# A change to a kernel

A Trainium2 kernel in Tile for eight cores. Each change is traced through the code before it is run; then its result is given, and at the end why.

## The inputs

From the reference program:

~~~python
D_MODEL = 1024
BATCH = 1
SEQ = 256
DEPTH = 2
GRID_W = 64
CTX_LEN = 256
N_MIXERS = 2
D_FF = 4 * D_MODEL
CONV_WIDTH = 31
CONV_DIM = D_MODEL
MLSTM_INNER = 2 * D_MODEL
MLSTM_HEADS = 4
MLSTM_HEAD_DIM = MLSTM_INNER // MLSTM_HEADS
QKV_CONV_WIDTH = 5
CHUNK = 128
N_A = (DEPTH + 1) // 2
N_B = DEPTH // 2
ALPHA = (2 * DEPTH) ** 0.25
BETA = (8 * DEPTH) ** -0.25
LN_EPS = 1e-5
kernel_name = 'hybrid_conformer_mlstm_dit_block'
_drawn_inputs = setup_float32
def setup_float32(seed: int = 0) -> dict:
    key = jax.random.key(0)
    ks = iter(jax.random.split(key, 48))
    def nrm(shape, scale):
        return jax.random.normal(next(ks), shape, jnp.float32) * scale
    D, E, H = D_MODEL, MLSTM_INNER, MLSTM_HEADS
    i_bias = nrm((N_B, 2, H), 0.1)
    f_bias = jnp.linspace(3.0, 6.0, H)[None, None, :] + nrm((N_B, 2, H), 0.1)
    b_gate = jnp.concatenate([i_bias[:, 0], f_bias[:, 0], i_bias[:, 1], f_bias[:, 1]], axis=-1)
    return {
        'x': nrm((BATCH, SEQ, D), 1.0),
        'c': nrm((BATCH, D), 1.0),
        'ctx': nrm((BATCH, CTX_LEN, D), 1.0),
        'c_ctx': nrm((D,), 1.0),
        'ada_w': nrm((DEPTH, D, 6 * D), 0.5 * D ** -0.5),
        'ada_b': nrm((DEPTH, 6 * D), 0.02),
        'ln1_g': 1.0 + nrm((DEPTH, D), 0.05),
        'ln1_b': nrm((DEPTH, D), 0.02),
        'ln2_g': 1.0 + nrm((DEPTH, D), 0.05),
        'ln2_b': nrm((DEPTH, D), 0.02),
        'mlp_w1': nrm((DEPTH, D, D_FF), D ** -0.5),
        'mlp_w2': nrm((DEPTH, D_FF, D), BETA * D_FF ** -0.5),
        'conv_w_pw1': nrm((N_A, D, 2 * CONV_DIM), D ** -0.5),
        'conv_b_pw1': nrm((N_A, 2 * CONV_DIM), 0.02),
        'conv_w_dw': nrm((N_A, CONV_WIDTH, CONV_DIM), CONV_WIDTH ** -0.5),
        'conv_b_dw': nrm((N_A, CONV_DIM), 0.02),
        'conv_ln_g': 1.0 + nrm((N_A, CONV_DIM), 0.05),
        'conv_ln_b': nrm((N_A, CONV_DIM), 0.02),
        'conv_w_pw2': nrm((N_A, CONV_DIM, D), BETA * CONV_DIM ** -0.5),
        'conv_b_pw2': nrm((N_A, D), 0.02),
        'ml_w_up': nrm((N_B, D, 2 * E), D ** -0.5),
        'ml_w_conv': nrm((N_B, QKV_CONV_WIDTH, E), QKV_CONV_WIDTH ** -0.5),
        'ml_b_conv': nrm((N_B, E), 0.02),
        'ml_w_q': nrm((N_B, E, E), E ** -0.5),
        'ml_w_k': nrm((N_B, E, E), E ** -0.5),
        'ml_w_v': nrm((N_B, E, E), E ** -0.5),
        'ml_w_gate': nrm((N_B, 3 * E, 4 * H), (3 * E) ** -0.5),
        'ml_b_gate': b_gate,
        'ml_w_o': nrm((N_B, E, 2 * E), E ** -0.5),
        'ml_b_o': nrm((N_B, 2 * E), 0.02),
        'ml_gn_g': 1.0 + nrm((N_B, E), 0.05),
        'ml_skip': 1.0 + nrm((N_B, E), 0.05),
        'ml_w_down': nrm((N_B, E, D), BETA * E ** -0.5),
    }
def setup_float32(seed=0):
    import zlib
    import numpy as np
    out = dict(_drawn_inputs(seed))
    spreads = {}
    factors = {'ada_b': 3.146,
     'conv_b_pw1': 8.0,
     'conv_b_dw': 8.0,
     'conv_ln_g': 8.0,
     'conv_ln_b': 22.548,
     'conv_b_pw2': 8.0,
     'ml_b_conv': 8.0,
     'ml_b_o': 25.839,
     'ml_gn_g': 28.757,
     'ml_skip': 27.235}
    for name, (base, spread) in spreads.items():
        noise = np.random.default_rng([zlib.crc32(name.encode()), seed]).standard_normal(out[name].shape)
        drawn = base * np.exp(spread * noise) if base else spread * noise
        out[name] = __import__('jax').numpy.asarray(drawn.astype(out[name].dtype))
    for name, factor in factors.items():
        out[name] = (out[name] * factor).astype(out[name].dtype)
    return out
def setup_inputs():
    return {k: jnp.asarray(v).astype(jnp.bfloat16) for k, v in setup_float32(0).items()}
~~~

## The kernel

This version passes the check below. Parts that the changes do not touch are left out, as marked.

~~~python
import ml_dtypes
import numpy as np
from concourse import bass, mybir
from concourse.libnrt import (
    TRN2_NUM_CORES_PER_NODE,
    PhysicalAddress,
    get_dma_mask_from_physical,
    logical_to_physical_core_id,
)
ALL = ("core_a", "core_b", "hbm")
GROUPS = [list(range(8))]
BF = mybir.dt.bfloat16
F32 = mybir.dt.float32
OP = mybir.AluOpType
AF = mybir.ActivationFunctionType
AX = mybir.AxisListType
ALPHA = 4.0 ** 0.25
EPS = 1e-5
T = 32
OUT = ((0, 16), (16, 48), (48, 88), (88, 128))
HALVES = ((0, 4), (4, 8))
THIRDS = ((0, 2), (2, 5), (5, 8))
def piece(buf, a, b):
    flat = buf[:].rearrange("p q r c -> p (q r c)")
    return flat[:, 256 * a:256 * b].rearrange("p (r c) -> p r c", r=8)
ADD, MUL, SUB, MAX, MIN = OP.add, OP.mult, OP.subtract, OP.max, OP.min
def input_shard_spec():
    return {
        "c": (None, ALL),
        "c_ctx": (ALL,),
        "ada_w": (None, ALL, None),
        "mlp_w1": (None, None, ALL),
        "mlp_w2": (None, ALL, None),
# ... lines 34 to 44 left out
def kernel(tc, ins, outs):
    with (
        tc.sbuf_pool(name="sb", bufs=1) as sb,
        tc.psum_pool(name="ps", bufs=8) as pp,
    ):
        Kernel(tc, ins, outs, sb, pp).run()
class Kernel:
    def __init__(self, tc, ins, outs, sb, pp):
        self.tc, self.nc, self.ins, self.outs, self.sb, self.pp = tc, tc.nc, ins, outs, sb, pp
        self.flip = 0
        self.gate = None
    def t(self, name, shape, dt=BF, tag=None, bufs=1):
        if tag is None:
            return self.sb.tile(shape, dt, name=name)
        return self.sb.tile(shape, dt, name=name, tag=tag, bufs=bufs)
    def psum(self, dt=F32):
        return self.pp.tile([128, 512 if dt == F32 else 1024], dt, name="ps")
    def load(self, out, in_, eng=None):
        ld = (eng or self.nc.sync).dma_start(out=out, in_=in_)
        if self.gate is not None:
            self.tc.add_manual_dep(
                ld.ins,
                self.gate.name,
                mybir.DependencyInfo(mybir.DependencyClass.Sync, mybir.DependencyReason.DATA),
                reason="bulk load yields the DMA queues to the exchange",
            )
        return ld
    def after_send(self):
        self.gate = self.last_src
    def evac(self, out, in_):
        self.flip ^= 1
        if self.flip:
            self.nc.scalar.copy(out=out, in_=in_)
        else:
            self.nc.vector.tensor_copy(out=out, in_=in_)
    def tt(self, out, a, b, op, eng=None):
        (eng or self.nc.vector).tensor_tensor(out=out, in0=a, in1=b, op=op)
    def send(self, out, in_, join=None, **pattern):
# ... lines 83 to 91 left out
        self.last_src = mk.ins
        if join is None:
            self.cc.wait_inc(sem, inc, acquire=[out])
        elif join[0] is None:
            join[0] = (sem, inc, out)
        else:
            self.cc.wait_inc(sem, inc + join[0][1], acquire=[join[0][2], out])
    def gather(self, out, in_, join=None):
        self.send(out, in_, join, repeat="R p f -> S p R f")
    def a2a(self, out, in_, join=None):
        self.send(out, in_, join, rearrange="R p S f -> S p R f")
    def run(self):
        t = self.t
        self.ar = [t(f"ar{i}", [128, 8, n], F32) for i, n in enumerate((32, 64))] * 2
        self.cr = [t(f"cr{s}", [128, 8, T]) for s in range(2)]
        ug0, ug1 = [t(f"ug0{s}", [128, 2, 8, 128]) for s in range(2)], [t(f"ug1{s}", [128, 2, 8, 128], tag=f"ug1{s}") for s in range(2)]
        prr = [t(f"prr{s}", [128, 2, 8, 128]) for s in range(2)]
        self.ug = [ug0, ug1, [None, ug0[1]]]
        self.prr = [prr, [None, prr[1]], [None, prr[0]]]
        self.og = ug0[0][:].rearrange("p a r c -> p (a r c)").rearrange("p (r f) -> p r f", r=8)
        self.xmg = [t(f"xmg{s}", [128, 2, 8, 256]) for s in range(2)]
        self.xcg = [t(f"xcg{s}", [128, 2, 8, 256]) for s in range(2)]
        self.mr = [t(f"mr{s}", [128, 8, T]) for s in range(3)]
        self.gr = t("gr", [128, 8, 16], F32)
        self.sr = t("sr", [128, 1024])
        self.st7r = t("st7r", [128, 9, 4], F32)
        shared = [*self.mr, *self.ar[0:2], *self.cr, *ug0, *ug1, *prr, *self.xmg, *self.xcg, self.gr, self.sr, self.st7r]
        self.sent = self.mark = 0
        self.marks = t("marks", [128, 64])
        with self.tc.collective(replica_groups=GROUPS, shared_outs=[b[:] for b in shared], sems=48) as cc:
            self.cc = cc
            E = mybir.EngineType
            with self.tc.manual_schedule(engines={E.PE, E.DVE, E.Activation, E.Pool}):
                self.body()
    def body(self):
        nc, t, ins = self.nc, self.t, self.ins
        V, S, P, PE = nc.vector, nc.scalar, nc.gpsimd, nc.tensor
# ... lines 129 to 132 left out
        sel[0:4] = np.tile(np.eye(4), (1, 32))
        blk = np.kron(np.eye(32), np.ones((4, 4))) / 1024
        mean = np.ones((128, 128)) / 1024
        consts = np.concatenate([eye, eye[:, ::-1], le, le.T, blk, mean, sel], axis=1).astype(ml_dtypes.bfloat16)
        pair = (np.kron(np.eye(4), np.ones((2, 2))) / 512).astype(np.float32)
        ctab = nc.inline_tensor(consts, name="own_consts")
# ... lines 139 to 147 left out
        cv = t("cv", [128, 2])
        awa, awb = [t("awa0", [128, 2048], tag="wd")], [t("awb0", [128, 4096], tag="wq")]
        xf = [t(f"xf{s}", [128, 2, 1024], tag="k4", bufs=3) for s in range(2)]
        xsrc = (ins["ctx"][0], ins["x"][0])
        self.load(awa[0][:, 0:1536], ins["ada_w"][0][:, 0:1536])
        self.load(cv[:, 0:1], ins["c_ctx"][:].rearrange("(p o) -> p o", o=1), S)
        self.load(cv[:, 1:2], ins["c"][0].rearrange("(p o) -> p o", o=1))
        self.load(awa[0][:, 1536:2048], ins["ada_w"][0][:, 1536:2048])
        cb = t("cb", [128, 7, 128])
        rA, rB, rC, rL = [t(f"r{n}", [128, 128]) for n in "ABCL"]
# ... lines 158 to 168 left out
        S.activation(out=sil[:], in_=cv[:], func=AF.Silu)
        wp1 = t("wp1", [128, 8, 2, 128], tag="wp1")
        def load_wp1(h):
            self.load(wp1[:, :, h], ins["conv_w_pw1"][0].rearrange("(k p) (h c) -> p k h c", p=128, h=2)[:, :, h, bass.ds(pid * 128, 128)])
        for z in (self.gw[1], *self.mr):
            P.memset(z[:], 0.0)
        for c, e in ((0, 0.0), (2, EPS)):
            P.memset(self.st7r[:, 8, c:c + 2], e)
        eps = t("eps", [128, 1], F32)
        V.memset(eps[:], EPS)
        self.eps = eps
        self.pw = [t(f"pw{i}", [128, 1], F32) for i in range(3)]
        for c, e in zip(self.pw, (-0.5, 0.5, -1.0)):
            V.memset(c[:], e)
        self.cc4 = [t(f"cc{i}", [T, 4], F32) for i in range(3)]
        for c in self.cc4:
            V.memset(c[:], 0.0)
        self.oneb = t("oneb", [128, 1])
        V.memset(self.oneb[:], 1.0)
        pA, pB, pC, pL = [t(f"p{n}", [128, 128], F32) for n in "ABCL"]
        def params(dst, src, n, copy=V.tensor_copy):
            ps = self.psum(BF)
            PE.transpose(ps[:, 0:n], src[0:n], ident[0:n, 0:n])
            copy(out=dst[:, 0:n], in_=ps[:, 0:n])
        av = [t(f"av{l}", [128, 48, 2], F32) for l in range(2)]
        def ada(l, m0, m1, i):
            n = (m1 - m0) * 2
            ps = self.psum()
            for m in range(m0, m1):
                PE.matmul(ps[:, 2 * (m - m0):2 * (m - m0) + 2], (awa[l][:, m * 128:(m + 1) * 128] if m < 16 else awb[l][:, (m - 16) * 128:(m - 15) * 128]), sil[:], start=True, stop=True)
            snd = t(f"as{i}", [128, n], F32)
            self.early = V.tensor_copy(out=snd[:], in_=ps[:, 0:n]).ins
            self.gather(self.ar[i][:], snd[:])
        def ada_sum(l, m0, m1, i, part=3):
            o = av[l][:, m0:m1]
            if part & 1:
                V.tensor_reduce(out=o, in_=self.ar[i][:].rearrange("p r (m c) -> p m c r", c=2), op=ADD, axis=AX.X)
            if part & 2:
                self.tt(o, o, (pA, pB)[l][:, m0:m1].unsqueeze(2).to_broadcast([128, m1 - m0, 2]), ADD)
        def two(ap):
            return ap.unsqueeze(2).to_broadcast([128, 8, 2])
        ada(0, 0, 16, 0)
        self.ident, self.warmer = one[:], self.gw[0][:]
        self.warm(3)
        self.ident, self.warmer = ident, awa[0][:, 0:512]
        ps = self.psum(BF)
        PE.transpose(ps[:, 0:79], rA[0:79], ident[0:79, 0:79])
        V.tensor_copy(out=pA[:, 0:48], in_=ps[:, 0:48])
        V.tensor_scalar_mul(out=pA[:, 48:79], in0=ps[:, 48:79], scalar1=0.5)
        dg = t("dg", [128, 31, 128], tag="wv")
        order = [15] + [j for j in range(31) if j != 15]
        def build_dg(eng, n0, n1):
            for j in order[n0:n1]:
                w = pA[:, 48 + j:49 + j]
                if eng is S:
                    S.activation(out=dg[:, j], in_=ident, func=AF.Copy, scale=w)
                else:
                    eng.tensor_scalar_mul(out=dg[:, j], in0=ident, scalar1=w)
        build_dg(S, 0, 3)
        build_dg(P, 3, 8)
        sc1 = t("sc1", [128, 8, 2], F32)
        ada_sum(0, 0, 16, 0)
        V.tensor_scalar_add(out=sc1[:], in0=av[0][:, 8:16], scalar1=1.0)
        self.gate = self.early
        load_wp1(1)
        load_wp1(0)
        for a in (512, 0):
            self.load(xf[1][:, :, a:a + 512], xsrc[1].rearrange("(a p) d -> p a d", p=128)[:, :, a:a + 512])
        self.load(cb[:, 5], ctab[:, 640:768])
        self.load(awb[0][:], ins["ada_w"][0][:, 2048:6144])
        wp2 = t("wp2", [128, 8, 1024], tag="big")
        vp2 = ins["conv_w_pw2"][0].rearrange("(k p) d -> p k d", p=128)
        xo = t("xo", [64, 1024], tag="Vx")
        for s in range(2):
            self.load(xo[s * T:s * T + T], xsrc[s][bass.ds(pid * T, T), :])
        for i, n in enumerate(("conv_ln_g", "conv_ln_b", "conv_b_pw2")):
            self.load(rL[8 * i:8 * i + 8], vec(ins[n][:]))
        self.load(wp2[:, 0:3], vp2[:, 0:3])
        self.load(rB[0:48], vec(ins["ada_b"][1:2]))
        for i, n in enumerate(("ln1_g", "ln1_b", "ln2_g", "ln2_b")):
            self.load(rB[48 + 16 * i:64 + 16 * i], vec(ins[n][:]))
        cf = t("cf", [128, 5, 128], F32)
        self.onek = cb[:, 5]
        later = cb[:, 0:4].rearrange("p a b -> p (a b)")
        self.cf = cf
        def turn(s):
            ps = [self.psum(BF) for _ in range(4)]
            for k in (4, 5, 6, 7, 0, 1, 2, 3):
                for a in range(2):
                    PE.transpose(ps[k // 2][:, (k % 2) * 256 + a * 128:(k % 2) * 256 + (a + 1) * 128], xf[s][:, a, k * 128:(k + 1) * 128], ident)
            return ps
        def pw1(s, px):
            u = t(f"u{s}", [128, 8, 256], tag="k4", bufs=3)
            for k in (4, 6, 0, 7, 1, 5, 2, 3):
# ... lines 263 to 297 left out
            def edge(j):
                d = j - 15
                return max(0, -d), L - max(0, d), d, pA[:, 48 + j:49 + j]
            def side_tap(j):
                a, b, d, w = edge(j)
                V.scalar_tensor_tensor(out=av_[:, :, a:b], in0=gv[:, :, a + d:b + d], scalar=w, in1=av_[:, :, a:b], op0=MUL, op1=ADD)
            def pool_taps(js):
                views = []
                for i, j in enumerate(js):
                    a, b, d, w = edge(j)
                    views.append((a, b, taps[i // 2][:, i % 2].rearrange("p (r l) -> p r l", l=L)[:, :, a:b]))
                    if s:
                        S.activation(out=views[-1][2], in_=gv[:, :, a + d:b + d], func=AF.Copy, scale=w)
                    else:
                        P.tensor_scalar_mul(out=views[-1][2], in0=gv[:, :, a + d:b + d], scalar1=w)
                for a, b, tv in views:
                    P.tensor_tensor(out=av_[:, :, a:b], in0=av_[:, :, a:b], in1=tv, op=ADD)
# ... lines 315 to 331 left out
            self.tt(cf_, pc[:, 0:256], acc[:], ADD)
            self.a2a(self.cr[s][:], c_[:])
            self.after_send()
        px0 = turn(0)
        g0 = pw1(0, px0)
        self.drain(g0, 1)
        params(pC, rC, 3)
        acc0, acc1 = [t(f"acc{s}", [128, 256], F32, tag="k1", bufs=8) for s in range(2)]
        S.activation(out=acc0[:], in_=self.gw[0][:, 0:256], func=AF.Identity, scale=0.0, bias=pC[:, 2:3])
        hbg = t("hbg", [128, 1], F32)
        V.tensor_scalar_mul(out=hbg[:], in0=pC[:, 1:2], scalar1=0.5)
        self.warm(2)
        glu = self.run_gen(g0)
        px1 = turn(1)
        self.warmer = later
        k0 = conv(0, glu)
        self.drain(k0, 1)
        P.tensor_copy(out=cf[:, 0], in_=ident)
        def glu1():
            self.glu1 = yield from pw1(1, px1)
        q1 = self.mid = glu1()
        self.drain(q1, 1)
        S.activation(out=acc1[:], in_=self.gw[0][:, 0:256], func=AF.Identity, scale=0.0, bias=pC[:, 2:3])
        self.drain(k0)
        ada(0, 16, 48, 1)
        self.after_send()
        self.load(wp2[:, 3:8], vp2[:, 3:8])
        w1, w2 = [], []
        def load_w1(l):
            w1.append(t(f"w1{l}", [128, 8, 512], tag="w1"))
            self.load(w1[l][:], ins["mlp_w1"][l].rearrange("(k p) f -> p k f", p=128))
        vw2 = ins["mlp_w2"][0].rearrange("(k p) f -> p k f", p=128)
        def load_w2(l, h):
            if h == 0:
                w2.append(t(f"w2{l}", [128, 4, 1024], tag="w2"))
            self.load(w2[l][:, 2 * h:2 * h + 2], ins["mlp_w2"][l].rearrange("(k p) f -> p k f", p=128)[:, 2 * h:2 * h + 2])
        load_w1(0)
        g4 = t("g4", [4, 2, 256])
        for i, n in enumerate(("ln2_g", "ln2_b")):
            self.load(g4[:, i], ins[n][1, :].rearrange("(m f) -> m f", m=4))
        gt = t("gt", [128, 2, 256])
        self.gt = gt
        self.drain(q1, 1)
        params(pL, rL, 24)
        gb = t("gb", [128, 8, 2], F32)
        pBa = t("pBa", [128, 64], F32)
        xps = None
        sc2 = t("sc2", [128, 8, 2], F32)
        G2, B2, G3, B3, G4, B4 = [t(n, [128, 8, 2], F32) for n in ("G2", "B2", "G3", "B3", "G4", "B4")]
        lnp = lambda base, l: pB[:, base + 8 * l:base + 8 * l + 8]
        g1, b1, g2, b2 = 48, 64, 80, 96
        def fold(G, B, gam, bet, sc, sh, eng=V):
            eng.tensor_scalar_add(out=sc2[:], in0=sc, scalar1=1.0)
            self.tt(G[:], sc2[:], two(gam), MUL, eng)
            self.tt(B[:], sc2[:], two(bet), MUL, eng)
            self.tt(B[:], B[:], sh, ADD, eng)
        base = t("base", [128, 2, 8, T], F32, tag="sS")
        GB = t("GB", [128, 8, 4])
        res = [None, None]
        kb = lambda ap: ap.unsqueeze(2).to_broadcast([128, 8, T])
        def pack(G, B):
            S.copy(out=GB[:].rearrange("p k (s c) -> p k s c", c=2)[:, :, :, 0], in_=G[:])
            S.copy(out=GB[:].rearrange("p k (s c) -> p k s c", c=2)[:, :, :, 1], in_=B[:])
# ... lines 395 to 408 left out
        def make_base(z):
            xv = xps[:, 0:512].rearrange("p (k z t) -> p z k t", z=2, t=T)[:, z]
            V.scalar_tensor_tensor(out=base[:, z], in0=xv, scalar=ALPHA, in1=kb(gb[:, :, z]), op0=MUL, op1=ADD)
        def front(s):
            c = self.cr[s]
            sq = t(f"sqc{s}", [128, 8, T], tag="kh", bufs=12)
            S.activation(out=sq[:], in_=c[:], func=AF.Square)
            yield
            hs, _, r = yield from self.normal(f"c{s}", c, sq, pL[:, 0:8], s == 0)
            yield
            self.tt(hs[:], hs[:], self.tb(self.spread(r)), MUL)
            self.tt(hs[:], hs[:], kb(pL[:, 8:16]), ADD)
            sa = t(f"sa{s}", [128, 8, T], tag="kh", bufs=12)
            S.activation(out=sa[:], in_=hs[:], func=AF.Silu)
            if s == 0:
                make_base(0)
                pack(G2, B2)
            yield
            f = t(f"fy{s}", [128, 8, T], F32, tag="k1", bufs=8)
            h = t(f"ha{s}", [128, 8, T], tag="kh", bufs=12)
            def half(q):
                a, ps = slice(4 * q, 4 * q + 4), self.psum()
                for m in range(4 * q, 4 * q + 4):
                    for k in range(8):
                        PE.matmul(ps[:, m % 4 * T:(m % 4 + 1) * T], wp2[:, k, m * 128:(m + 1) * 128], sa[:, k], start=k == 0, stop=k == 7)
                self.tt(f[:, a], ps[:, 0:128].rearrange("p (k t) -> p k t", t=T), av[0][:, 16 + 4 * q:20 + 4 * q, s].unsqueeze(2).to_broadcast([128, 4, T]), MUL)
                self.tt(h[:, a], f[:, a], base[:, s][:, a], ADD)
            if s:
                sq = t("q_a1", [128, 8, T], tag="kh", bufs=12)
                for q in range(2):
                    half(q)
                    S.activation(out=sq[:, 4 * q:4 * q + 4], in_=h[:, 4 * q:4 * q + 4], func=AF.Square)
                yield
                res[s] = yield from self.finish("a1", h, sq, G2[:, :, 1], B2[:, :, 1], self.ug[0][1], True, pBa[:, 0:8], pBa[:, 16:24])
                return
            res[s] = yield from self.to_mlp(f"a{s}", h, G2[:, :, s], self.ug[0][s], s, s, pBa[:, 0:8], pBa[:, 16:24], half=half)
        c0 = front(0)
        self.drain(c0, 1)
        ada_sum(0, 16, 48, 1)
        self.drain(c0, 1)
        self.drain(q1)
        params(pB, rB, 112, S.copy)
        fold(G2, B2, lnp(g1, 0), lnp(b1, 0), av[0][:, 32:40], av[0][:, 24:32], P)
        c1 = conv(1, self.glu1)
        self.drain(c1, 1)
        self.tt(gb[:], av[0][:, 16:24], two(pL[:, 16:24]), MUL)
        self.drain(c0, 1)
        xps = self.psum(BF)
        for k in range(8):
            PE.transpose(xps[:, k * 64:(k + 1) * 64], xo[:, k * 128:(k + 1) * 128], ident[0:64, 0:64])
        self.drain(c1, 1)
        self.drain(c0, 1)
        self.drain(c1, 2)
        self.drain(c0, 1)
        self.drain(c1)
        self.drain(c0, 1)
        make_base(1)
        V.tensor_scalar_mul(out=pBa[:], in0=pB[:, 48:112], scalar1=ALPHA)
        rg = rows(0)
        self.drain(rg, 2)
        load_w2(0, 0)
        self.load(w2[0][:, 2:3], vw2[:, 2:3])
        self.load(cb[:, 1:5].rearrange("p a b -> p (a b)"), ctab[:, 128:640])
        self.load(cb[:, 6], ctab[:, 768:896])
        m0 = self.mlp("m00", self.ug[0][0], w1[0], w2[0], self.prr[0][0], av[0][:, 40:48, 0], self.gw[0], self.mr[0])
        self.drain(m0, 1)
        c1 = front(1)
        self.drain(c1, 1)
        self.run_gen(rg)
        self.drain(c0, 1)
        self.load(w2[0][:, 3:4], vw2[:, 3:4])
        self.drain(c1, 1)
        awa.append(t("awa1", [128, 2048], tag="wd"))
        self.load(awa[1][:], ins["ada_w"][1][:, 0:2048])
        self.load(rC[0:10], ins["ml_w_conv"][0].rearrange("t (j p) -> (t j) p", p=128))
        self.load(rC[10:12], vec(ins["ml_b_conv"][:]))
        self.load(rC[12:14], vec(ins["ml_skip"][:]))
        wup = t("wup", [128, 8, 2, 256])
        for h in range(2):
            self.load(wup[:, :, h], ins["ml_w_up"][0].rearrange("(k p) (h c) -> p k h c", p=128, h=2)[:, :, h, bass.ds(pid * 256, 256)])
        wv, wk = [t(f"w{n}", [128, 16, 256], tag=f"w{n}") for n in "vk"]
        self.drain(m0, 2)
        self.drain(c1, 1)
        self.drain(m0, 3)
        self.drain(c1, 1)
        vv = ins["ml_w_v"][0].rearrange("(k p) c -> p k c", p=128)
        self.load(wv[:, 0:12], vv[:, 0:12])
        self.drain(m0, 2)
        self.drain(c1, 2)
        self.drain(m0, 1)
        ada(1, 0, 16, 2)
        params(pC, rC, 14)
        self.drain(m0, 1)
        self.drain(c1, 1)
        self.drain(m0)
        self.after_send()
        self.load(wv[:, 12:16], vv[:, 12:16])
        self.drain(c0)
        self.drain(c1)
        awb.append(t("awb1", [128, 4096], tag="wq"))
        self.load(awb[1][:], ins["ada_w"][1][:, 2048:6144])
        vk = ins["ml_w_k"][0].rearrange("(k p) c -> p k c", p=128)
        self.load(wk[:], vk)
        def lnb(s):
            res[s] = yield from self.to_up(f"b{s}", self.prr[0][s], res[s], G3[:, :, s], B3[:, :, s], self.ug[1][s], s == 1, pBa[:, 32:40], pBa[:, 48:56])
        xco = []
        wd = t("wd", [128, 2, 1024], tag="wd")
        wo = t("wo", [128, 16, 2, 256], tag="big")
        vo = ins["ml_w_o"][0].rearrange("(k p) (d c) -> p k d c", p=128, d=2)[:, :, :, bass.ds(pid * 256, 256)]
        pcv = t("pcv", [128, 256], F32)
        P.memset(pcv[:, 0:1], 0.0)
        def up(s):
            xm = t(f"xm{s}", [128, 512])
            jc = [None] if s else None
            for j in range(2):
# ... lines 524 to 526 left out
                S.copy(out=xm[:, j * 256:(j + 1) * 256], in_=ps[:, 0:256])
                self.gather(self.xmg[s][:, j], xm[:, j * 256:(j + 1) * 256])
            if s == 0:
                src, q = xm[:, 0:256], t("pq", [128, 256], F32, tag="k1", bufs=8)
# ... lines 531 to 535 left out
            for j in range(2):
# ... lines 537 to 548 left out
                S.activation(out=xc[:, j * 256:(j + 1) * 256], in_=ac[:], func=AF.Silu)
                self.gather(self.xcg[s][:, j], xc[:, j * 256:(j + 1) * 256], jc)
            xco.append(xc)
        m1, l0 = self.mlp("m01", self.ug[0][1], w1[0], w2[0], self.prr[0][1], av[0][:, 40:48, 1], None, None), lnb(0)
        self.drain(m1, 2)
        ada_sum(1, 0, 16, 2)
        fold(G3, B3, lnp(g2, 0), lnp(b2, 0), av[1][:, 8:16], av[1][:, 0:8])
        self.drain(l0, 2)
        self.drain(m1, 2)
        self.drain(l0, 2)
        self.drain(m1, 4)
        self.drain(l0)
        self.drain(m1)
        up0 = up(0)
        self.drain(up0, 1)
        l1 = lnb(1)
        self.drain(l1, 1)
        self.drain(up0, 2)
        ada(1, 16, 48, 3)
        self.after_send()
        wq = t("wq", [128, 16, 256], tag="wq")
# ... lines 570 to 574 left out
        kT, qT = kq[:, 0], kq[:, 1]
        def project(w, src, dst, s, split=False, halves=False):
            if halves:
                ps = [self.psum() for _ in range(2)]
                for half in range(2):
                    for j in range(2):
                        for kk in range(8 * half, 8 * half + 8):
                            PE.matmul(ps[j][:, 0:256], w[:, kk % 8 * 2 + kk // 8, j * 128:(j + 1) * 128], src[s][:, half, kk % 8], start=kk == 0, stop=kk == 15)
                S.copy(out=dst[:, 0, s * 256:(s + 1) * 256], in_=ps[0][:, 0:256])
                V.tensor_copy(out=dst[:, 1, s * 256:(s + 1) * 256], in_=ps[1][:, 0:256])
                return
                yield
# ... lines 587 to 592 left out
            if split:
                S.copy(out=dst[:, 0, s * 256:(s + 1) * 256], in_=ps[0][:, 0:256])
                V.tensor_copy(out=dst[:, 1, s * 256:(s + 1) * 256], in_=ps[1][:, 0:256])
                return
            self.evac(dst[:, :, s * 256:(s + 1) * 256], ps[0][:].rearrange("p (j t) -> p j t", j=2))
        v0 = project(wv, self.xmg, vT, 0)
        self.drain(v0, 1)
# ... lines 600 to 617 left out
        def zproj():
            ps = self.psum()
            for j in range(2):
                for k in range(8):
                    PE.matmul(ps[:, j * 256:(j + 1) * 256], wup[:, k, 1, j * 128:(j + 1) * 128], self.ug[1][1][:, k // 4, :, (k % 4) * T:(k % 4 + 1) * T], start=k == 0, stop=k == 7)
            yield
            th = t("thz", [128, 512], tag="k1", bufs=8)
            sz = t("sz", [128, 512], tag="k1", bufs=8)
            S.activation(out=th[:], in_=ps[:], func=AF.Tanh, scale=0.5)
            yield
            V.scalar_tensor_tensor(out=sz[:], in0=th[:], scalar=1.0, in1=ps[:], op0=ADD, op1=MUL)
            return sz
# ... lines 630 to 645 left out
        def turn_q(n, eng):
            ps = self.psum(BF)
            for i in range(8):
                PE.transpose(ps[:, i * 128:(i + 1) * 128], wq[:, 4 * n + i // 2, i % 2 * 128:(i % 2 + 1) * 128], ident)
            wT.append(t(f"wT{n}", [128, 8, 128], tag="k2", bufs=4))
            o = wT[n][:].rearrange("p a b -> p (a b)")
            if eng is S:
                S.copy(out=o, in_=ps[:])
            else:
                V.tensor_copy(out=o, in_=ps[:])
        def fold_q(n):
            if n == 0:
                pG.append(self.psum())
            for i in range(8):
                o = (4 * n + i // 2) * 16
                PE.matmul(pG[0][:, o:o + 16], wT[n][:, i], wg[:, 0, i % 2], start=i % 2 == 0, stop=i % 2 == 1)
        turn_q(0, S)
        turn_q(1, S)
        self.drain(project(wk, self.xcg, kT, 0, halves=True))
        ada_sum(1, 16, 48, 3)
        fold(G4, B4, lnp(g1, 1), lnp(b1, 1), av[1][:, 32:40], av[1][:, 24:32])
        pack(G4, B4)
# ... lines 668 to 678 left out
        S.copy(out=Gq[:].rearrange("p a b -> p (a b)"), in_=pG[0][:, 0:256])
# ... lines 680 to 686 left out
        V.tensor_scalar_mul(out=bg8[0:1], in0=bg[:], scalar1=0.125)
# ... lines 688 to 732 left out
        def out_gate():
            for tau in range(2):
                PE.matmul(po[tau][:], one[:], bo[:], start=True, stop=False)
                for kk in range(16):
                    PE.matmul(po[tau][:], self.xmg[1][:, kk // 8, kk % 8, tau * 128:(tau + 1) * 128], wo[:, kk % 8 * 2 + kk // 8].rearrange("p d c -> p (d c)"), start=False, stop=kk == 15)
                    if kk % 4 == 3:
                        yield
# ... lines 740 to 742 left out
        S.copy(out=gt[:].rearrange("p a b -> p (a b)"), in_=ps[:])
        prs = t("prs_dn", [128, 2, 8, 128], tag="k4", bufs=3)
        dn = [self.psum() for _ in range(8)]
        def down(m, k):
            PE.matmul(dn[m][:, 0:256], wd[:, k, m * 128:(m + 1) * 128], y[:, k], start=k == 0, stop=k == 1)
        for m in range(2):
            down(m, 0)
        for a, b in THIRDS:
            dst = piece(prs, a, b)
            for m in range(a, b):
                if m >= 2:
                    down(m, 0)
                down(m, 1)
                o, src = dst[:, :, (m - a) * T:(m - a + 1) * T], dn[m][:, 0:256].rearrange("p (r t) -> p r t", t=T)
                if m % 2:
                    S.activation(out=o, in_=src, func=AF.Copy, scale=av[1][:, 16 + m:17 + m, 1])
                else:
                    V.tensor_scalar_mul(out=o, in0=src, scalar1=av[1][:, 16 + m:17 + m, 1])
            self.a2a(piece(self.prr[1][1], a, b), dst)
        h = t("hd1", [128, 8, T], tag="kh", bufs=12)
        def half(q):
            a, b = THIRDS[q]
            ps, src = self.psum(), piece(self.prr[1][1], a, b)
            for r in range(8):
                PE.matmul(ps[:, 0:(b - a) * T], ident, src[:, r], start=r == 0, stop=r == 7)
            if q < 2:
                self.warm(1)
            self.tt(h[:, a:b], ps[:, 0:(b - a) * T].rearrange("p (k t) -> p k t", t=T), res[1][0][:, a:b], ADD)
        td = self.to_mlp("d1", h, G4[:, :, 1], self.ug[2][1], 1, 2, pBa[:, 8:16], pBa[:, 24:32], True, half, THIRDS)
        m1 = self.mlp("m11", self.ug[2][1], w1[1], w2[1], self.prr[2][1], av[1][:, 40:48, 1], self.gw1, self.mr[2], True, THIRDS)
        self.drain(td, 1)
        self.drain(m1, 2)
        self.drain(td, 1)
        self.drain(m1, 5)
        self.drain(td, 1)
        self.drain(m1, 2)
        last = self.run_gen(td)
        fin = self.final(last, self.prr[2][1])
        self.drain(fin, 1)
        self.drain(m1)
        self.drain(fin)
        ov = self.outs[0][0].rearrange("t (m f) -> (t m) f", m=4).rearrange("(r p) f -> p r f", p=128)
        for q, (a, b) in enumerate(OUT):
            (nc.sync if q % 2 else nc.scalar).dma_start(out=ov[a:b], in_=self.og[a:b])
    def warm(self, n):
        ps = self.psum()
        for _ in range(n):
            self.nc.tensor.matmul(ps[:], self.ident, self.warmer, start=True, stop=True)
    def drain(self, gen, n=1000):
        for _ in range(n):
            try:
                next(gen)
            except StopIteration:
                return
    def run_gen(self, gen):
        while True:
            try:
                next(gen)
            except StopIteration as stop:
                return stop.value
    def weave(self, *gens):
        gens = list(gens)
        while gens:
            for g in list(gens):
                try:
                    next(g)
                except StopIteration:
                    gens.remove(g)
    def pow(self, out, in_, e):
        c = self.pw[{-0.5: 0, 0.5: 1, -1.0: 2}[e]]
        self.nc.gpsimd.tensor_tensor(out=out, in0=in_, in1=c[0:in_.shape[0], 0:1].to_broadcast(in_.shape), op=OP.pow)
    def tb(self, ap):
        return ap.unsqueeze(1).to_broadcast([128, 8, T])
    def moments(self, name, h, sq, mcol=None):
        V, PE = self.nc.vector, self.nc.tensor
# ... lines 818 to 827 left out
        mt, mq = [self.t(f"mo{i}_{name}", [T, T], F32, tag="mo", bufs=4) for i in range(2)]
        if mcol is None:
            mcol = v[:, 3:4]
        V.scalar_tensor_tensor(out=mt[:], in0=pb[0:T, 0:T], scalar=-1.0, in1=self.cf[0:T, 0, 0:T], op0=MUL, op1=MUL, accum_out=mcol)
        V.scalar_tensor_tensor(out=mq[:], in0=pc[0:T, 0:T], scalar=EPS, in1=self.cf[0:T, 0, 0:T], op0=ADD, op1=MUL, accum_out=v[:, 1:2])
        V.scalar_tensor_tensor(out=v[:, 0:1], in0=mcol, scalar=mcol, in1=v[:, 1:2], op0=MUL, op1=SUB)
        V.tensor_scalar(out=v[:, 0:1], in0=v[:, 0:1], scalar1=-1.0, scalar2=EPS, op0=MUL, op1=MAX)
        return pb[:, 0:T], v
    def spread(self, col):
        ps = self.psum()
        self.nc.tensor.matmul(ps[:, 0:T], col.to_broadcast([T, 128]), self.cf[0:T, 0, 0:T], start=True, stop=True)
        return ps[:, 0:T]
    def normal(self, name, h, sq, G, stop=False):
        mean, v = self.moments(name, h, sq)
        self.pow(v[:, 1:2], v[:, 0:1], -0.5)
        if stop:
            yield
        hm = self.t(f"hm_{name}", [128, 8, T], F32, tag="k1", bufs=8)
        hs = self.t(f"hs_{name}", [128, 8, T], F32, tag="k1", bufs=8)
        self.tt(hm[:], h[:], self.tb(mean), SUB)
        self.tt(hs[:], hm[:], G.unsqueeze(2).to_broadcast([128, 8, T]), MUL)
        return hs, hm, v[:, 1:2]
    def residual(self, name, hm, r, gam, bet, token=False):
        P = self.nc.gpsimd
# ... lines 852 to 862 left out
    def to_mlp(self, name, h, G, ug, s, i, gam, bet, token=False, half=None, parts=HALVES):
        nc, t = self.nc, self.t
        V, S, P, PE = nc.vector, nc.scalar, nc.gpsimd, nc.tensor
        sq = t(f"q_{name}", [128, 8, T], tag="kh", bufs=12)
        if half is None:
            S.activation(out=sq[:], in_=h[:], func=AF.Square)
            yield
        u = t(f"u_{name}", [128, 8, T], tag="u", bufs=3)
        for q, (a, b) in enumerate(parts):
            if half:
                half(q)
                S.activation(out=sq[:, a:b], in_=h[:, a:b], func=AF.Square)
            self.tt(u[:, a:b], h[:, a:b], G[:, a:b].unsqueeze(2).to_broadcast([128, b - a, T]), MUL)
            self.gather(piece(ug, a, b), u[:, a:b].rearrange("p k t -> p (k t)"))
        yield
        cc = self.cc4[i]
        mean, v = self.moments(name, h, sq, cc[:, 2 * s:2 * s + 1])
        self.pow(cc[:, 2 * s + 1:2 * s + 2], v[:, 0:1], 0.5)
        if token:
            self.pow(v[:, 1:2], v[:, 0:1], -0.5)
        yield
        hm = t(f"hm_{name}", [128, 8, T], F32, tag="k1", bufs=8)
        self.tt(hm[:], h[:], self.tb(mean), SUB)
        ps = self.psum()
        PE.matmul(ps[0:4, 0:T], cc[:], self.cf[0:T, 0, 0:T], start=True, stop=True)
        row = t(f"rw_{name}", [4, T], tag="rw", bufs=2)
        S.copy(out=row[:], in_=ps[0:4, 0:T])
        self.gather(self.mr[i][0:4], row[:])
        self.after_send()
        if not token:
            self.pow(v[:, 1:2], v[:, 0:1], -0.5)
        if token:
            V.tensor_scalar_mul(out=v[:, 2:3], in0=v[:, 1:2], scalar1=v[:, 1:2])
        yield
        sm = t(f"sm_{name}", [128, 2, T], F32, tag="sm", bufs=4)
        r = self.spread(v[:, 1:2])
        S.copy(out=sm[:, 0], in_=r)
        if token:
            return self.residual(name, hm, sm[:, 0], gam, bet, token), v[:, 2:3]
        S.activation(out=sm[:, 1], in_=r, func=AF.Square)
        return self.residual(name, hm, sm[:, 0], gam, bet, token), sm[:, 1]
    def to_up(self, name, prr, res, G, B, ug, keep, gam, bet):
        nc, t = self.nc, self.t
        S = nc.scalar
        old, r2 = res
        if r2 is not None:
            f = t(f"f_{name}", [128, 8, T], F32, tag="k1", bufs=8)
        h = t(f"h_{name}", [128, 8, T], tag="kh", bufs=12)
# ... lines 911 to 915 left out
        for q in range(2):
# ... lines 917 to 922 left out
            pv = ps[:, 0:128].rearrange("p (k t) -> p k t", t=T)
            if r2 is None:
                self.tt(h[:, a], pv, old[:, a], ADD)
            else:
# ... lines 927 to 932 left out
    def finish(self, name, h, sq, G, B, ug, keep, gam, bet):
        nc, t = self.nc, self.t
        S = nc.scalar
# ... lines 936 to 939 left out
        for q in range(2):
            a = slice(4 * q, 4 * q + 4)
            self.tt(hs[:, a], hs[:, a], self.tb(r)[:, a], MUL)
            self.tt(u[:, a], hs[:, a], B[:, a].unsqueeze(2).to_broadcast([128, 4, T]), ADD)
            self.gather(ug[:, q], u[:, a].rearrange("p k t -> p (k t)"))
        if not keep:
            return None
        sm = t(f"sm_{name}", [128, 2, T], F32, tag="sm", bufs=4)
        S.copy(out=sm[:, 0], in_=r)
        yield
        return self.residual(name, hm, sm[:, 0], gam, bet), None
    def final(self, last, prr):
        nc, t = self.nc, self.t
        V, S, P, PE = nc.vector, nc.scalar, nc.gpsimd, nc.tensor
# ... lines 954 to 960 left out
        V.tensor_copy(out=st[:, 2:3], in_=pr[:, 0:1])
# ... lines 962 to 965 left out
        V.tensor_copy(out=base[:], in_=pb[:, 0:256])
# ... lines 967 to 984 left out
        V.tensor_scalar(out=m2[:], in0=pmu[:, 0:1], scalar1=pmu[:, 0:1], scalar2=EPS, op0=MUL, op1=SUB)
        V.tensor_copy(out=mu, in_=pmu[:, 0:1])
        V.scalar_tensor_tensor(out=v, in0=pe2[:, 0:1], scalar=m2[:], in1=self.eps[:], op0=SUB, op1=MAX)
        self.pow(r, v, -0.5)
        hf = t("hf_e1", [128, 256], F32, tag="k1", bufs=8)
        V.scalar_tensor_tensor(out=hf[:], in0=h[:], scalar=mu, in1=self.gt[:, 0], op0=SUB, op1=MUL)
        ob = t("ob_e1", [128, 256], tag="kh", bufs=12)
        V.scalar_tensor_tensor(out=ob[:], in0=hf[:], scalar=r, in1=self.gt[:, 1], op0=MUL, op1=ADD)
        for a, b in OUT:
            self.gather(self.og[a:b], ob[a:b])
    def mlp(self, name, ug, w1, w2, prr, gate, gw, mr, token=False, parts=HALVES):
        nc, t = self.nc, self.t
        hid = t(f"hid_{name}", [128, 4, 256], tag="k2", bufs=4)
        cols = {k: piece(ug, a, b)[:, :, (k - a) * T:(k - a + 1) * T] for a, b in parts for k in range(a, b)}
        def ff1(p_, f, k):
            nc.tensor.matmul(p_, w1[:, k, f * 128:(f + 1) * 128], cols[k], start=k == 0, stop=gw is None and k == 7)
        p1 = [self.psum()[:, 0:256] for _ in range(4)]
        lag = len(parts) - 2
# ... lines 1003 to 1010 left out
        for f in range(4 + lag):
# ... lines 1012 to 1015 left out
            if f < 0:
                continue
            if gw is not None:
                nc.tensor.matmul(p1[f], gw[:, f * 128:(f + 1) * 128], mr[:].rearrange("p r t -> p (r t)"), start=False, stop=True)
            rl = t(f"rl_{name}{f}", [128, 256], tag="kh", bufs=12)
# ... lines 1021 to 1023 left out
        def mm(p_, m, k, sub=None):
            src = hid[:, k] if sub is None else hid[:, k].rearrange("p (r t) -> p r t", t=T)[:, :, sub]
            nc.tensor.matmul(p_, w2[:, k, m * 128:(m + 1) * 128], src, start=k == 0, stop=k == 3)
        yield from self.reduce_out(mm, name, prr, gate, 4, token)
    def reduce_out(self, mm, name, prr, gate, nk=2, token=False):
# ... lines 1029 to 1042 left out
        for q in range(2):
            if token and q:
                for sub in (slice(0, T // 2), slice(T // 2, T)):
                    for i in range(4):
                        m, ps = 2 * i + 1, self.psum()
                        for k in range(nk):
                            mm(ps[:, 0:128], m, k, sub)
                        dst = prs[:, 1].rearrange("p r (t i) -> p r t i", i=4)[:, :, sub, i]
                        src = ps[:, 0:128].rearrange("p (r t) -> p r t", r=8)
                        if i % 2:
                            self.nc.scalar.activation(out=dst, in_=src, func=AF.Copy, scale=gate[:, m:m + 1])
                        else:
                            self.nc.vector.tensor_scalar_mul(out=dst, in0=src, scalar1=gate[:, m:m + 1])
                    c = slice(4 * sub.start, 4 * sub.stop)
                    self.a2a(prr[:, 1, :, c], prs[:, 1, :, c])
                return
            for i in range(4):
# ... lines 1060 to 1068 left out
                if token:
                    dst = prs[:, q].rearrange("p r (t i) -> p r t i", i=4)[:, :, :, i]
                else:
                    dst = prs[:, q].rearrange("p r (i t) -> p r i t", t=T)[:, :, i]
                src = ps[:, 0:256].rearrange("p (r t) -> p r t", t=T)
                if i % 2:
                    self.nc.scalar.activation(out=dst, in_=src, func=AF.Copy, scale=gate[:, m:m + 1])
                else:
                    self.nc.vector.tensor_scalar_mul(out=dst, in0=src, scalar1=gate[:, m:m + 1])
                if i == 1:
                    yield
# ... lines 1080 to 1082 left out
    def fold_half(self, ps, prr, i, token=False):
        for r in range(8):
            a, b = (prr[:, i, r], self.ident) if token else (self.ident, prr[:, i, r])
            self.nc.tensor.matmul(ps[:, 0:128], a, b, start=r == 0, stop=r == 7)
    def pair_send(self, dst, src):
        tc, cc = self.tc, self.cc
        sem = cc.sems[self.sent]
        self.sent += 1
        inc = None
        for arm in tc.SwitchCoreId([mybir.EngineType.Pool], n=TRN2_NUM_CORES_PER_NODE):
# ... lines 1093 to 1099 left out
            inc = n
            cc.remote_dma(dst[:], src[:], remote_sem=sem, pid=pa.pnc, routing_id=pa.rid, dma_engine_mask=mask)
        self.mark += 1
        mk = self.nc.gpsimd.memset(self.marks[:, self.mark:self.mark + 1], 0.0)
        tc.keep_in_program_order(mk)
        self.last_src = mk.ins
        cc.wait_inc(sem, inc, acquire=[dst[:]])
    def attention(self, cb, ident, one, pm, Vx, sS, po, og, mb, gsk, xs, zp, rows):
        nc, t = self.nc, self.t
        V, S, P, PE = nc.vector, nc.scalar, nc.gpsimd, nc.tensor
# ... lines 1110 to 1116 left out
        G = t("G", [128, 4, 4], F32)
        V.tensor_reduce(out=G[:].rearrange("p a b -> p (a b)"), in_=self.gr[:].rearrange("p r f -> p f r"), op=ADD, axis=AX.X)
# ... lines 1119 to 1122 left out
        V.scalar_tensor_tensor(out=ab[:], in0=gf, scalar=-1.0, in1=gf, op0=MUL, op1=MIN)
        S.activation(out=ab[:], in_=ab[:], func=AF.Exp)
        S.activation(out=ab[:], in_=ab[:], func=AF.Ln, bias=1.0)
        S.preload_act_table_set("exp_and_others")
        V.scalar_tensor_tensor(out=lf[:], in0=gf, scalar=0.0, in1=ab[:], op0=MIN, op1=SUB)
        lh = t("lh", [128, 2, 4, 2])
        V.scalar_tensor_tensor(out=lh[:, 0], in0=gf, scalar=0.0, in1=ab[:], op0=MIN, op1=SUB)
# ... lines 1130 to 1132 left out
        before = (((0, 1, 4), (1, 2, 4), (2, 3, 4)), ((1, 0, 1), (1, 2, 4), (0, 2, 4), (3, 2, 3)))
# ... lines 1134 to 1145 left out
        V.tensor_copy(out=Fc[:].rearrange("p a b -> p (a b)"), in_=pf[:, 0:8])
        Bs = t("Bs", [128, 2, 4], F32)
        V.tensor_scalar_add(out=Bs[:], in0=Bc[:], scalar1=float(np.log(512.0 ** -0.5)))
# ... lines 1149 to 1157 left out
        def exps(d):
            M, pt_ = Mx[d], pts[d]
            for kap in (2, 3):
                q0 = (kap - 2) * 128
                e = t(f"E{d}{kap}", [128, 128], F32, tag="kh", bufs=12)
                V.scalar_tensor_tensor(out=e[:], in0=M[:, q0:q0 + 128], scalar=Bc[:, d, kap:kap + 1], in1=mb[:, d], op0=SUB, op1=MAX)
                S.activation(out=pt_[1][:, kap - 2, q0:q0 + 128], in_=e[:], func=AF.Exp, scale=-1.0, bias=lsc[:])
            for kap in (0, 1):
                S.activation(out=pt_[0][:, kap], in_=M, func=AF.Exp, scale=-1.0, bias=Bs[:, d, kap:kap + 1])
            kf, q0 = (2, 128) if d == 0 else (3, 0)
            S.activation(out=pt_[1][:, kf - 2, q0:q0 + 128], in_=M[:, q0:q0 + 128], func=AF.Exp, scale=-1.0, bias=Bs[:, d, kf:kf + 1])
        def weights(d):
            W, pt_ = Ws[d], pts[d]
            kf = 2 + d
            ko = 3 - d
            qo = (ko - 2) * 128
            self.tt(W[:, ko, qo:qo + 128], Sb[:, ko * 256 + qo:ko * 256 + qo + 128], pt_[1][:, ko - 2, qo:qo + 128], MUL)
            self.tt(W[:, 0:2].rearrange("p a b -> p (a b)"), Sb[:, 0:512], pt_[0][:].rearrange("p a b -> p (a b)"), MUL)
            self.tt(W[:, kf], Sb[:, kf * 256:(kf + 1) * 256], pt_[1][:, kf - 2], MUL)
# ... lines 1177 to 1185 left out
        V.tensor_tensor_scan(out=mx[:, 0], data0=pbs[0][:], data1=zb, initial=0.0, op0=MAX, op1=MAX)
        self.drain(og, 1)
        ot = t("ot", [128, 2, 512])
        S.activation(out=ot[:, 0], in_=po[0][:], func=AF.Tanh, scale=0.5)
        exps(0)
        V.tensor_tensor_scan(out=mx[:, 1], data0=pbs[1][:], data1=zb, initial=0.0, op0=MAX, op1=MAX)
# ... lines 1192 to 1203 left out
        V.tensor_scalar_add(out=ot[:, 0], in0=ot[:, 0], scalar1=1.0)
# ... lines 1205 to 1211 left out
        S.activation(out=m4[:], in_=m4[:], func=AF.Exp, scale=-1.0, bias=ln2[:])
        ev = [t(f"ev{d}", [128, 256], tag="kh", bufs=12) for d in range(2)]
        def numer(d):
            for tau in range(2):
                ks = [0, 1, 2, 3] if tau == 1 - d else [0, 1, 2 + tau]
                ps = self.psum()
                for i, kap in enumerate(ks):
                    PE.matmul(ps[:, 0:257], Ws[d][:, kap, tau * 128:(tau + 1) * 128], Vx[:, kap, 0:257], start=i == 0, stop=i == len(ks) - 1)
                nums[d][tau] = ps
            for tau in range(2):
                ps = nums[d][tau]
                V.tensor_scalar(out=den[:, d, tau:tau + 1], in0=ps[:, 256:257], scalar1=-1.0, scalar2=ps[:, 256:257], op0=MUL, op1=MAX)
        def invert(d):
            self.tt(den[:, d], den[:, d], m4[:, d], MAX)
            V.reciprocal(out=den[:, d], in_=den[:, d])
        def early(d):
            invert(d)
            V.scalar_tensor_tensor(out=hp[0][:, d], in0=nums[d][0][:, 0:256], scalar=den[:, d, 0:1], in1=ot[:, 0, d * 256:(d + 1) * 256], op0=MUL, op1=MUL)
            S.activation(out=ev[d][:], in_=nums[d][1][:, 0:256], func=AF.Copy, scale=den[:, d, 1:2])
        def combine(tau):
            V.scalar_tensor_tensor(out=hs[:, tau], in0=hp[tau][:, 0], scalar=1.0, in1=hp[tau][:, 1], op0=MUL, op1=ADD, accum_out=s7c[:, 0, tau:tau + 1])
# ... lines 1233 to 1240 left out
        S.activation(out=sq[:], in_=hs[:, 0], func=AF.Square, accum_out=s7c[:, 1, 0:1])
# ... lines 1242 to 1244 left out
        V.scalar_tensor_tensor(out=sq2[:], in0=hs[:, 1], scalar=1.0, in1=hs[:, 1], op0=MUL, op1=MUL, accum_out=s7c[:, 1, 1:2])
# ... lines 1246 to 1258 left out
        V.tensor_reduce(out=tot[:], in_=self.st7r[:].rearrange("p r f -> p f r"), op=ADD, axis=AX.X)
# ... lines 1260 to 1280 left out
~~~

## The check

Each version is built for the chip and then run in the instruction-level simulator with its race detector on. The run must end, and the outputs must be finite and agree with the reference within bounds. A version can fail by a data race, a semaphore race, a deadlock, NaN or inf, wrong values, a read of memory that it has not written, or a refusal by the build. The simulator fills memory that was never written with NaN and refuses most reads of bytes that still belong to an earlier tile. Tile gives a tile its slot at its first write; tiles of one tag take their slots in the order in which the code first writes them, while other ready work may be reordered; a deadlock over slots is found when the kernel is built.

## Change 1, to the kernel above

~~~diff
--- before.py
+++ after.py
@@ -191,18 +191,18 @@
             PE.transpose(ps[:, 0:n], src[0:n], ident[0:n, 0:n])
             copy(out=dst[:, 0:n], in_=ps[:, 0:n])
         av = [t(f"av{l}", [128, 48, 2], F32) for l in range(2)]
-        def ada(l, m0, m1, i):
+        def ada(l, m0, m1, i, dst=None):
             n = (m1 - m0) * 2
             ps = self.psum()
             for m in range(m0, m1):
                 PE.matmul(ps[:, 2 * (m - m0):2 * (m - m0) + 2], (awa[l][:, m * 128:(m + 1) * 128] if m < 16 else awb[l][:, (m - 16) * 128:(m - 15) * 128]), sil[:], start=True, stop=True)
             snd = t(f"as{i}", [128, n], F32)
             self.early = V.tensor_copy(out=snd[:], in_=ps[:, 0:n]).ins
-            self.gather(self.ar[i][:], snd[:])
-        def ada_sum(l, m0, m1, i, part=3):
+            self.gather(self.ar[i][:] if dst is None else dst, snd[:])
+        def ada_sum(l, m0, m1, i, part=3, src=None):
             o = av[l][:, m0:m1]
             if part & 1:
-                V.tensor_reduce(out=o, in_=self.ar[i][:].rearrange("p r (m c) -> p m c r", c=2), op=ADD, axis=AX.X)
+                V.tensor_reduce(out=o, in_=(self.ar[i][:] if src is None else src).rearrange("p r (m c) -> p m c r", c=2), op=ADD, axis=AX.X)
             if part & 2:
                 self.tt(o, o, (pA, pB)[l][:, m0:m1].unsqueeze(2).to_broadcast([128, m1 - m0, 2]), ADD)
         def two(ap):
@@ -235,7 +235,7 @@
         for a in (512, 0):
             self.load(xf[1][:, :, a:a + 512], xsrc[1].rearrange("(a p) d -> p a d", p=128)[:, :, a:a + 512])
         self.load(cb[:, 5], ctab[:, 640:768])
-        self.load(awb[0][:], ins["ada_w"][0][:, 2048:6144])
+        self.load(awb[0][:, 0:3072], ins["ada_w"][0][:, 2048:5120])
         wp2 = t("wp2", [128, 8, 1024], tag="big")
         vp2 = ins["conv_w_pw2"][0].rearrange("(k p) d -> p k d", p=128)
         xo = t("xo", [64, 1024], tag="Vx")
@@ -353,7 +353,8 @@
         self.drain(q1, 1)
         S.activation(out=acc1[:], in_=self.gw[0][:, 0:256], func=AF.Identity, scale=0.0, bias=pC[:, 2:3])
         self.drain(k0)
-        ada(0, 16, 48, 1)
+        arx, ary = self.ar[1][:, :, 0:48], self.ar[0][:, :, 0:16]
+        ada(0, 16, 40, 1, arx)
         self.after_send()
         self.load(wp2[:, 3:8], vp2[:, 3:8])
         w1, w2 = [], []
@@ -366,6 +367,7 @@
                 w2.append(t(f"w2{l}", [128, 4, 1024], tag="w2"))
             self.load(w2[l][:, 2 * h:2 * h + 2], ins["mlp_w2"][l].rearrange("(k p) f -> p k f", p=128)[:, 2 * h:2 * h + 2])
         load_w1(0)
+        self.load(awb[0][:, 3072:4096], ins["ada_w"][0][:, 5120:6144])
         g4 = t("g4", [4, 2, 256])
         for i, n in enumerate(("ln2_g", "ln2_b")):
             self.load(g4[:, i], ins[n][1, :].rearrange("(m f) -> m f", m=4))
@@ -444,7 +446,7 @@
             res[s] = yield from self.to_mlp(f"a{s}", h, G2[:, :, s], self.ug[0][s], s, s, pBa[:, 0:8], pBa[:, 16:24], half=half)
         c0 = front(0)
         self.drain(c0, 1)
-        ada_sum(0, 16, 48, 1)
+        ada_sum(0, 16, 40, 1, src=arx)
         self.drain(c0, 1)
         self.drain(q1)
         params(pB, rB, 112, S.copy)
@@ -474,6 +476,7 @@
         self.drain(m0, 1)
         c1 = front(1)
         self.drain(c1, 1)
+        ada(0, 40, 48, 4, ary)
         self.run_gen(rg)
         self.drain(c0, 1)
         self.load(w2[0][:, 3:4], vw2[:, 3:4])
@@ -496,6 +499,7 @@
         self.drain(m0, 2)
         self.drain(c1, 2)
         self.drain(m0, 1)
+        ada_sum(0, 40, 48, 4, src=ary)
         ada(1, 0, 16, 2)
         params(pC, rC, 14)
         self.drain(m0, 1)
~~~

### Trace

1. Hunks in order.
   - `ada` and `ada_sum` gain `dst=None` and `src=None`. They replace `self.ar[i][:]` where given.
   - The load of `awb[0]` (tag "wq") is cut to columns 0:3072, from `ada_w` columns 2048:5120.
   - `arx` is `self.ar[1][:, :, 0:48]` and `ary` is `self.ar[0][:, :, 0:16]`. `ada(0, 16, 48, 1)` becomes `ada(0, 16, 40, 1, arx)`.
   - After `load_w1(0)` the tail `awb[0][:, 3072:4096]` is loaded from columns 5120:6144.
   - `ada_sum(0, 16, 48, 1)` becomes `ada_sum(0, 16, 40, 1, src=arx)`.
   - `ada(0, 40, 48, 4, ary)` is added before `self.run_gen(rg)`. It uses one more PSUM tile, a tile `as4`, and one more exchange with its semaphore.
   - `ada_sum(0, 40, 48, 4, src=ary)` is added directly before `ada(1, 0, 16, 2)`.

2. Shapes of the split.
   - For m = 16..39, n = 24 * 2 = 48. The first weight slice is awb 0:128, m = 28 reads 1536:1664, and m = 39 reads 2944:3072. All of these lie inside the first load.
   - `as1` is [128, 48] and `arx` is [128, 8, 48].
   - For m = 40..47, n = 16. m = 40 reads 3072:3200 and m = 47 reads 3968:4096, which is the tail load. The source columns 2048 + 3072 = 5120 agree.
   - `ary` is [128, 8, 16] and splits into m = 8, c = 2.
   - In `arx` the row stride stays 64 floats and in `ary` it stays 32, so each is a stepped view with its partitions in dim 0. `send` already takes sliced targets, for example `prr[:, 1, :, c]`.
   - The tile `as4` adds 64 bytes per partition and `as1` shrinks by 64 bytes, so no space sum is needed.

3. Is the "wq" slot given away before the late matmuls? `awb[1]` shares the tag with one buffer. Its first write, `self.load(awb[1][:], ...)`, comes after `self.drain(c1)`, well below `ada(0, 40, 48, 4, ary)`. Tile makes that load wait for the last matmul on `awb[0]`. The tail load is written before its reader in the code, so the read is ordered after it.

4. Who reads `av[0]` 16:40 and 40:48?
   - `half` takes 16..23, `fold` takes 24:32 and 32:40, and `gb` takes 16:24. All are covered by `ada_sum(0, 16, 40, 1, src=arx)`.
   - 40:48 is the gate of `m00` and `m01`. `m01` starts after the new `ada_sum`.
   - `m00` is stepped 1 + 2 + 3 + 2 + 1 = 9 times before it. Does its ninth step already reach `scale=gate[:, m:m + 1]` in `reduce_out`? That would read columns nobody has written.
   - The yields of `mlp` and the head of `reduce_out` are partly left out, so the count cannot be closed. This remains a possible uninitialized read.

5. Semaphores: `ada` with i = 4 adds one `send`, while `sems=48` is unchanged. The lines of `send` that take the semaphore, and several of the senders, are left out, so the total cannot be formed. No verdict rests on it.

6. May the early reuse of `ar0` by i = 4 overtake the first read of `ar0`?
   - That read is `ada_sum(0, 0, 16, 0)` on VectorE at core Y, before its conv stage. Y's `self.tt(cf_, pc[:, 0:256], acc[:], ADD)` and `self.a2a(self.cr[s][:], c_[:])` follow it.
   - Core X reads `cr[0]` from every core in `front(0)` and exchanges `ug[0][0]`, all of it before it reaches `ada(0, 40, 48, 4, ary)`.
   - So a message from Y, sent after the read, stands between the two accesses. The chain is there in the printed order, apart from the hidden part of conv.

7. The other end of that reuse: who next writes the bytes of `ary`?
   - `self.ar = [...(32, 64)] * 2` makes `self.ar[2]` the same tile as `self.ar[0]`.
   - `ada(1, 0, 16, 2)` passes no `dst`, so it gathers into `self.ar[2][:]`, which is [128, 8, 32]. Row r of every core, columns 0:32, is overwritten, and columns 0:16 are `ary`.
   - Within one core, the new `ada_sum` reads `ary` and the next line starts the exchange that writes it.

8. Is the remote write ordered behind the remote read? Take cores X and Y.
   - Y's sequence: send its i = 4 share, wait for all eight shares, `V.tensor_reduce` over `ary`, then its own i = 2 send.
   - X's sequence is the same. X's i = 2 send needs X's matmuls, X's `V.tensor_copy` into `as2`, and X's Pool queue.
   - X's earlier wait on the i = 4 semaphore proves that Y has sent its share. It does not prove that Y has reduced what it received.
   - For order, a message must leave Y after Y's `tensor_reduce` and be awaited by X before X's i = 2 send. Between `ada_sum(0, 40, 48, 4, src=ary)` and `ada(1, 0, 16, 2)` there is no line at all, so no such message exists.

9. Could something else on X carry the order?
   - The waits on X before that line come from `m0`, `c0` and `c1` exchanges. Y issued its parts of those above its own `ada_sum`, so they show only that Y had come that far.
   - The printed `wait_inc(..., acquire=[out])` orders the receiver's reads after arrival. It gives a sender no news of the peer's reads.
   - Tile's own dependency on `ar0` covers accesses of its own core. The engines are independent processors joined only through semaphores, as the Trainium skill's overview says, and another core's write has no semaphore here tied to Y's VectorE read.
   - X's row in Y's `ar0` may therefore be written while Y's VectorE is still reading columns 0:16 of it.

10. Comparison with the old order.
    - Before the change, the use of `ar0` preceding i = 2 was the first sum. The conv exchange and the MLP exchanges lay between the two, as in step 6.
    - For `ar1`, the read of `arx` and the gather of `ada(1, 16, 48, 3)` are still separated by the `ug`, `prr` and `xmg` exchanges. That reuse remains ordered.
    - Only the pair `ary` / i = 2 lost its intervening exchange.

11. Weighing.
    - The unordered remote write against the local read of `ar0` columns 0:16 follows wholly from printed lines and holds on every schedule, since no chain exists to be found. Even if the timing leaves the numbers right, the race detector has an unordered pair.
    - The early gate read (step 4) and the semaphore count (step 5) hang on unseen lines and rank below.
    - The forecast is a data race on `ar0` between core Y's `tensor_reduce` over `ary` and another core's i = 2 gather.

Verdict before the run: it fails with a data race (chance of passing: 10 in 100).

### Result

The version failed with a data race.

~~~text
concourse.bass_interp.WorkerRaceCondition: Worker process crashed during simulation: 1 (exit code 1), 2 (exit code 1), 3 (exit code 1), 4 (exit code 1), 5 (exit code 1), 6 (exit code 1), 7 (exit code 1), 8 (exit code 1)
Worker 1 raised bass_rust.RaceCondition: Multi-core race on ar0_100: prior op issued by core 0, current op issued by core 3 (detected on core 0)
WRITE(ar0_100) without proper synchronization with prior op READ(ar0_100) which is core 0 DVE instruction #97, but this WRITE is only synchronized with core 0 DVE instructions through #73.
Prior Instruction I-996 : DVE TensorReduce wait:S[DMAHOSTGEN3_88]>=32 out=[dt.float32@av0_192_set+80:[[96, 128], [1, 16]]] in=[dt.float32@ar0_100_set:[[256, 128], [1, 16], [32, 8]]] op=AluOpType.add axis=AxisListType.X  update:S[DVE_88]++1 layer=timed_kernel
Current Instruction I-1017 :  PL RemoteDMABroadcastHostgenTriggerAnt wait:S[DVE_88]>=99 out=[dt.float32@ar0_100_set:[[256, 128], [1, 256]]] in=[dt.float32@as2_1015_set:[[32, 128], [1, 32]]] contiguous_bytes=128 remote_sem=109 remote_sem_name=collective_8_88 local_sem_update=SyncUpdate(sync_type='semaphore', id=162, ant_name='DMAHOSTGEN1_88', update_mode='sem-add-imm', update_value=16, update_reg=None) src_stride_d=0 src_stride_i=262144 src_stride_j=0 dst_stride_s=128 dst_stride_i=262144 dst_stride_j=0 dim_i=128 dim_j=1 dst_shared=False cce=0 cce_dtype=0 replica_group_size=8 port_peer_only=Fals [cut]
Prior Instruction Traceback:
File "kernel.py", line 50, in kernel
Kernel(tc, ins, outs, sb, pp).run()
File "kernel.py", line 125, in run
self.body()
File "kernel.py", line 502, in body
ada_sum(0, 40, 48, 4, src=ary)
File "kernel.py", line 205, in ada_sum
V.tensor_reduce(out=o, in_=(self.ar[i][:] if src is None else src).rearrange("p r (m c) -> p m c r", c=2), op=ADD, axis=AX.X)
~~~

## Trying a fix

Steps 7 and 8 found this fault: `tensor_reduce` over `ary` is I-996, core 0's DVE #97, and core 3's `as2` gather is I-1017, ordered only through #73. Moving `ary` to the idle columns 48:64 of `ar1` puts the awaited i = 2 exchange before overwrite i = 3. Step 4's possible early gate read is answered by summing sooner.

~~~diff
--- before.py
+++ after.py
@@ -354,5 +354,5 @@
         S.activation(out=acc1[:], in_=self.gw[0][:, 0:256], func=AF.Identity, scale=0.0, bias=pC[:, 2:3])
         self.drain(k0)
-        arx, ary = self.ar[1][:, :, 0:48], self.ar[0][:, :, 0:16]
+        arx, ary = self.ar[1][:, :, 0:48], self.ar[1][:, :, 48:64]
         ada(0, 16, 40, 1, arx)
         self.after_send()
@@ -491,4 +491,5 @@
             self.load(wup[:, :, h], ins["ml_w_up"][0].rearrange("(k p) (h c) -> p k h c", p=128, h=2)[:, :, h, bass.ds(pid * 256, 256)])
         wv, wk = [t(f"w{n}", [128, 16, 256], tag=f"w{n}") for n in "vk"]
+        ada_sum(0, 40, 48, 4, src=ary)
         self.drain(m0, 2)
         self.drain(c1, 1)
@@ -500,5 +501,4 @@
         self.drain(c1, 2)
         self.drain(m0, 1)
-        ada_sum(0, 40, 48, 4, src=ary)
         ada(1, 0, 16, 2)
         params(pC, rC, 14)
~~~

The i = 2 send follows the reduce over `ary` on VectorE, and each core reduces i = 2 before it sends i = 3, so the next overwrite is ordered. The columns of `arx` and `ary` are disjoint. After the move only one step of `m00` precedes the sum, so its gate should be written in time. No tile, byte or semaphore is added to the failing version. Hidden lines of `send` and the semaphore total remain the risk, a small one. Chance of passing: 88 in 100.

The patched version passed the check.

The run confirms that the race is gone; on a chip the patched version was not run. New columns for `ary` cure the fault. The earlier `ada_sum` answers step 4's doubt, a guess at left-out lines: nothing shows that an early gate read existed.

## Why change 1 failed

A push into a peer's buffer needs a chain from the peer's last read to the send. The rule comes from the message and the code, where `wait_inc` only makes this core's later accesses wait. Before the change, the conv and MLP exchanges gave i = 2 that chain from the first sum. On a chip the harm is possible (not run): if core 0 lags, i = 2 data can enter its gate sums.

The trace in hindsight. Steps 7 and 8 decided it: the alias of `ar[2]` and `ar[0]`, then the missing message between the reduce and the i = 2 send.

Step 10 says "Only the pair `ary` / i = 2 lost its intervening exchange". That pair did not exist before the change, so it had none to lose. Step 10 also counts `xmg` among the exchanges that separate the read of `arx` from `ada(1, 16, 48, 3)`. The first printed read of `xmg` is in `project(wv, self.xmg, vT, 0)`, below that send, so the printed lines do not show that `xmg` orders anything there. The chain can rest on `ug` and `prr`, whose reads lie partly in left-out lines.

The nine `m0` steps in step 4 and the slice bounds in step 2 recount correctly. The patched version makes the same number of sends as the failing one, so step 5's doubt closes as far as the check goes. Step 4's doubt stays open for the failing version: the patched version moves the sum, and the failing run reported the race alone. Steps 4 and 5, and the conv part of step 6, rested on left-out lines.

To carry over. When a change parks new data in part of an exchange buffer, list every name that aliases the buffer and find the next remote write into it. Look for a chain of messages, direct or through other cores, that starts after each peer's last read and that the writer's send is ordered behind. Check the new push against the earlier reads of its bytes in the same way.
